# Tail of the layer: block selection woven into the dense expert pass, gathered experts turned into generators with their stages interleaved, and pool order adjusted

A Trainium2 kernel in Tile, reviewed for correctness before it was run.

## The reference

~~~python
import math
import jax, jax.numpy as jnp
from jax import lax
import numpy as np
D_MODEL = 1024
BATCH = 1
SEQ = 1024
DEPTH = 1
CHUNK = 64
Q_BLOCK = 128
EPS = 1e-6
DIFF_HEADS = 8
DIFF_DH = 64
DIFF_W = DIFF_HEADS * 2 * DIFF_DH
CH_HEADS = 8
CH_DH = 64
CH_W = CH_HEADS * CH_DH
CH_LEFT = 8
REL_CLIP = 128
PEER_HEADS = 8
PEER_NKEYS = 128
PEER_NEXP = PEER_NKEYS * PEER_NKEYS
PEER_DKEY = 128
PEER_TOPK = 16
PEER_BLOCK = 128
IN_SIZES = (DIFF_W, DIFF_W, DIFF_W, CH_W, CH_W, CH_W, D_MODEL, D_MODEL)
IN_COLS = sum(IN_SIZES)
IN_SPLITS = tuple(int(s) for s in np.cumsum(IN_SIZES)[:-1])
kernel_name = "hybrid_diffattn_chunkattn_peer"
def rmsnorm(x, w):
    xf = x.astype(jnp.float32)
    y = xf * lax.rsqrt(jnp.mean(xf * xf, axis=-1, keepdims=True) + EPS)
    return (y * w.astype(jnp.float32)).astype(x.dtype)
def alibi_slopes(n_heads):
    return jnp.exp2(-8.0 * jnp.arange(1, n_heads + 1, dtype=jnp.float32) / n_heads)
def diff_attention(q, k, v, lq1, lk1, lq2, lk2, subln_w, lam_init):
    B, S = q.shape[0], q.shape[1]
    nqb = S // Q_BLOCK
    f32 = jnp.float32
    lam = (jnp.exp(jnp.sum(lq1.astype(f32) * lk1.astype(f32)))
           - jnp.exp(jnp.sum(lq2.astype(f32) * lk2.astype(f32))) + lam_init)
    k1, k2 = k[..., 0, :], k[..., 1, :]
    qb = jnp.moveaxis(q.reshape(B, nqb, Q_BLOCK, DIFF_HEADS, 2, DIFF_DH), 1, 0)
    slopes = alibi_slopes(DIFF_HEADS)
    kpos = jnp.arange(S, dtype=jnp.int32)
    scale = DIFF_DH ** -0.5
    def block(args):
        qblk, bi = args
        qpos = bi * Q_BLOCK + jnp.arange(Q_BLOCK, dtype=jnp.int32)
        dist = jnp.abs(qpos[:, None] - kpos[None, :]).astype(f32)
        bias = -slopes[:, None, None] * dist
        allowed = (kpos[None, :] // CHUNK) <= (qpos[:, None] // CHUNK)
        def probs(qq, kk):
            s = jnp.einsum('bqhd,bkhd->bhqk', qq, kk).astype(f32) * scale + bias
            return jax.nn.softmax(jnp.where(allowed, s, -jnp.inf), axis=-1)
        a = probs(qblk[..., 0, :], k1) - lam * probs(qblk[..., 1, :], k2)
        return jnp.einsum('bhqk,bkhe->bqhe', a.astype(v.dtype), v)
    o = lax.map(block, (qb, jnp.arange(nqb, dtype=jnp.int32)))
    o = jnp.moveaxis(o, 0, 1).reshape(B, S, DIFF_HEADS, 2 * DIFF_DH)
    o = rmsnorm(o, subln_w) * (1.0 - lam_init)
    return o.reshape(B, S, DIFF_W)
def chunk_attention(q, k, v, rel_table):
    B, S = q.shape[0], q.shape[1]
    nc = S // CHUNK
    band = (CH_LEFT + 1) * CHUNK
    f32 = jnp.float32
    qc = q.reshape(B, nc, CHUNK, CH_HEADS, CH_DH)
    pad = ((0, 0), (CH_LEFT * CHUNK, 0), (0, 0), (0, 0))
    kp = jnp.pad(k, pad).reshape(B, nc + CH_LEFT, CHUNK, CH_HEADS, CH_DH)
    vp = jnp.pad(v, pad).reshape(B, nc + CH_LEFT, CHUNK, CH_HEADS, CH_DH)
    kb = jnp.concatenate([kp[:, j:j + nc] for j in range(CH_LEFT + 1)], axis=2)
    vb = jnp.concatenate([vp[:, j:j + nc] for j in range(CH_LEFT + 1)], axis=2)
    r = jnp.arange(band, dtype=jnp.int32)
    qi = jnp.arange(CHUNK, dtype=jnp.int32)
    rel = qi[:, None] - r[None, :] + CH_LEFT * CHUNK
    bias = rel_table[:, jnp.clip(rel, -REL_CLIP, REL_CLIP) + REL_CLIP].astype(f32)
    valid = (jnp.arange(nc, dtype=jnp.int32)[:, None] * CHUNK - CH_LEFT * CHUNK + r[None, :]) >= 0
    s = jnp.einsum('bcqhd,bckhd->bhcqk', qc, kb).astype(f32) * (CH_DH ** -0.5) + bias[:, None]
    s = jnp.where(valid[:, None, :], s, -jnp.inf)
    p = jax.nn.softmax(s, axis=-1)
    o = jnp.einsum('bhcqk,bckhd->bcqhd', p.astype(v.dtype), vb)
    return o.reshape(B, S, CH_W)
def peer(xn, wq, keys, u, v):
    B, S, D = xn.shape
    xt = xn.reshape(-1, PEER_BLOCK, D)
    f32 = jnp.float32
    def block(xb):
        q = (xb @ wq).reshape(PEER_BLOCK, PEER_HEADS, 2, PEER_DKEY // 2)
        s1 = jnp.einsum('thd,hnd->thn', q[:, :, 0], keys[:, 0]).astype(f32)
        s2 = jnp.einsum('thd,hnd->thn', q[:, :, 1], keys[:, 1]).astype(f32)
        v1, i1 = lax.top_k(s1, PEER_TOPK)
        v2, i2 = lax.top_k(s2, PEER_TOPK)
        cand = (v1[..., :, None] + v2[..., None, :]).reshape(PEER_BLOCK, PEER_HEADS, PEER_TOPK * PEER_TOPK)
        sc, ci = lax.top_k(cand, PEER_TOPK)
        e = (jnp.take_along_axis(i1, ci // PEER_TOPK, axis=-1) * PEER_NKEYS
             + jnp.take_along_axis(i2, ci % PEER_TOPK, axis=-1))
        g = jax.nn.softmax(sc, axis=-1)
        ue = u[e]
        ve = v[e]
        hid = jnp.einsum('thkd,td->thk', ue, xb).astype(f32)
        a = (jax.nn.gelu(hid, approximate=False) * g).astype(xb.dtype)
        return jnp.einsum('thk,thkd->td', a, ve)
    return lax.map(block, xt).reshape(B, S, D)
def setup_inputs(seed: int = 0) -> dict:
    key = jax.random.key(seed)
    ks = jax.random.split(key, 20)
    n = jax.random.normal
    f32 = jnp.float32
    L, D = DEPTH, D_MODEL
    return {
        "x": n(ks[0], (BATCH, SEQ, D), f32),
        "norm1_w": 1.0 + 0.02 * n(ks[1], (L, D), f32),
        "w_in": n(ks[2], (L, D, IN_COLS), f32) * D ** -0.5,
        "b_gate": 0.01 * n(ks[3], (L, 2 * D), f32),
        "diff_lq1": 0.1 * n(ks[4], (L, DIFF_DH), f32),
        "diff_lk1": 0.1 * n(ks[5], (L, DIFF_DH), f32),
        "diff_lq2": 0.1 * n(ks[6], (L, DIFF_DH), f32),
        "diff_lk2": 0.1 * n(ks[7], (L, DIFF_DH), f32),
        "diff_subln_w": 1.0 + 0.02 * n(ks[8], (L, 2 * DIFF_DH), f32),
        "chunk_rel_bias": 0.1 * n(ks[9], (L, CH_HEADS, 2 * REL_CLIP + 1), f32),
        "w_branch_diff": n(ks[10], (L, DIFF_W, D), f32) * DIFF_W ** -0.5,
        "w_branch_chunk": n(ks[11], (L, CH_W, D), f32) * CH_W ** -0.5,
        "w_out": n(ks[12], (L, D, D), f32) * D ** -0.5,
        "norm2_w": 1.0 + 0.02 * n(ks[13], (L, D), f32),
        "peer_wq": n(ks[14], (L, D, PEER_HEADS * PEER_DKEY), f32) * D ** -0.5,
        "peer_keys": n(ks[15], (L, PEER_HEADS, 2, PEER_NKEYS, PEER_DKEY // 2), f32) * (PEER_DKEY // 2) ** -0.5,
        "peer_u": n(ks[16], (L, PEER_NEXP, D), f32) * D ** -0.5,
        "peer_v": n(ks[17], (L, PEER_NEXP, D), f32) * D ** -0.5,
        "final_norm_w": 1.0 + 0.02 * n(ks[18], (D,), f32),
    }
def reference(x, norm1_w, w_in, b_gate, diff_lq1, diff_lk1, diff_lq2, diff_lk2, diff_subln_w,
              chunk_rel_bias, w_branch_diff, w_branch_chunk, w_out, norm2_w, peer_wq, peer_keys,
              peer_u, peer_v, final_norm_w):
    B, S, D = x.shape
    h = x
    for l in range(DEPTH):
        lam_init = 0.8 - 0.6 * math.exp(-0.3 * l)
        xn = rmsnorm(h, norm1_w[l])
        proj = xn @ w_in[l]
        qd, kd, vd, qc, kc, vc, gd, gc = jnp.split(proj, IN_SPLITS, axis=-1)
        o_d = diff_attention(qd.reshape(B, S, DIFF_HEADS, 2, DIFF_DH),
                             kd.reshape(B, S, DIFF_HEADS, 2, DIFF_DH),
                             vd.reshape(B, S, DIFF_HEADS, 2 * DIFF_DH),
                             diff_lq1[l], diff_lk1[l], diff_lq2[l], diff_lk2[l], diff_subln_w[l], lam_init)
        o_c = chunk_attention(qc.reshape(B, S, CH_HEADS, CH_DH), kc.reshape(B, S, CH_HEADS, CH_DH),
                              vc.reshape(B, S, CH_HEADS, CH_DH), chunk_rel_bias[l])
        g_d = jax.nn.sigmoid(gd + b_gate[l, :D])
        g_c = jax.nn.sigmoid(gc + b_gate[l, D:])
        merged = g_d * (o_d @ w_branch_diff[l]) + g_c * (o_c @ w_branch_chunk[l])
        h = h + merged @ w_out[l]
        h = h + peer(rmsnorm(h, norm2_w[l]), peer_wq[l], peer_keys[l], peer_u[l], peer_v[l])
    return rmsnorm(h, final_norm_w)
_drawn_inputs = setup_inputs
def setup_inputs(seed=0):
    import zlib
    import numpy as np
    out = dict(_drawn_inputs(seed))
    spreads = {}
    factors = {'norm1_w': 3.607,
     'b_gate': 8.0,
     'diff_lk1': 4.352,
     'diff_lq2': 4.58,
     'diff_subln_w': 6.741,
     'chunk_rel_bias': 8.0,
     'norm2_w': 8.0,
     'peer_wq': 4.093,
     'peer_keys': 4.087,
     'peer_u': 4.519,
     'peer_v': 4.069,
     'final_norm_w': 2.907}
    for name, (base, spread) in spreads.items():
        noise = np.random.default_rng([zlib.crc32(name.encode()), seed]).standard_normal(out[name].shape)
        drawn = base * np.exp(spread * noise) if base else spread * noise
        out[name] = __import__('jax').numpy.asarray(drawn.astype(out[name].dtype))
    for name, factor in factors.items():
        out[name] = (out[name] * factor).astype(out[name].dtype)
    return out
~~~

## The kernel before

This version passed the check below.

Parts that the change does not touch are left out, as marked.

~~~python
from contextlib import ExitStack
import concourse.bass as bass
import concourse.tile as tile
from concourse import mybir
from concourse._compat import with_exitstack
F32 = mybir.dt.float32
F32R = mybir.dt.float32r
BF16 = mybir.dt.bfloat16
I32 = mybir.dt.int32
U32 = mybir.dt.uint32
AF = mybir.ActivationFunctionType
OP = mybir.AluOpType
P = 128
D = 1024
S = 1024
NB = S // P
KC = D // P
H = 8
EPS = 1e-6
BIG = 1.0e30
LAM_INIT = 0.2
TK = 16
NCH = 128
QD, KD, VD, QC, KCT, VC, GATE = 0, 8, 16, 24, 28, 32, 36
GROUPS = [[0, 1], [2, 3, 4, 5, 6, 7]]
DBLK = [2, 3, 4, 5]
SBLK = [0, 1, 6, 7]
ND = len(DBLK)
DT = ND * P
VBUFS = 4
RBUFS = 2
ABUFS = 4
TB = 32
JG = 4
PBUFS = 4
LAG = 1
GLAG = 2
GACT = 2
W1N = 46
HALVES = (slice(0, 64), slice(64, 128))
WBUFS = 3
GBUFS = 5
def weave(main, n, *sides):
    at = [0] * len(sides)
    i = 0
    for _ in main:
        i += 1
        for k, (g, m) in enumerate(sides):
            while at[k] < m * min(i, n) // n:
                next(g, None)
                at[k] += 1
    for g, _ in sides:
        for _ in g:
            pass
def chain(*gens):
    for g in gens:
        yield from g
@with_exitstack
def layer_kernel(ctx, tc, x, w1, w_in, b_gate, lq1, lk1, lq2, lk2, subln, rel,
                 w_bd, w_bc, w_out, w2, wq, keyst, u, v, ut, wf, identd, dmd, iotad, out):
    nc = tc.nc
    PSUM = bass.MemoryType.PSUM
    con = ctx.enter_context(tc.tile_pool(name="con", bufs=1))
    gp = ctx.enter_context(tc.tile_pool(name="gath", bufs=GBUFS))
    sms = ctx.enter_context(tc.tile_pool(name="sms", bufs=2))
    wp = ctx.enter_context(tc.tile_pool(name="wp", bufs=2))
    yza = ctx.enter_context(tc.tile_pool(name="yza", bufs=1))
    tkp = ctx.enter_context(tc.tile_pool(name="tkp", bufs=1))
    drp = ctx.enter_context(tc.tile_pool(name="dr", bufs=1, space=bass.MemoryType.DRAM))
    def load(pool, shape, src, name):
        t = pool.tile(shape, F32, name=name)
        nc.sync.dma_start(t, src)
        return t
    ident = load(con, [P, P], identd, "ident")
    iota = con.tile([P, P], F32, name="iota")
    sub = con.tile([P, 1], F32, name="sub")
    hbg = con.tile([P, 16], F32, name="hbg")
    w1c = load(con, [P, KC], w1, "w1c")
    iotaj = con.tile([P, TK, TK], BF16, name="iotaj")
    xn2d = [drp.tile([P, D], F32, name=f"xn2d{b}") for b in range(NB)]
    hd = [drp.tile([P, D], F32, name=f"hd{b}") for b in range(NB)]
    gdr = [drp.tile([P, NCH, TB], F32, name=f"gdr{i}") for i in range(DT // TB)]
    rst = {}
    ond = [drp.tile([P, 4 * P], F32, name=f"ond{h}") for h in range(H)]
    ocd = [drp.tile([P, 4 * P], F32, name=f"ocd{h}") for h in range(4)]
    cst = con.tile([P, 3], F32, name="cst")
    for i, c in enumerate((EPS, -0.5 * EPS, 1.5)):
        nc.vector.memset(cst[:, i:i + 1], c)
    def rsqrt(pool, ss, n, inv):
        m = ss.shape[0]
        kw = {} if n == 1 else {"bufs": 1}
        r0 = pool.tile([P, n], F32, name="nr0", tag=f"nr0{n}", **kw)[:m, :n]
        hm = pool.tile([P, n], F32, name="nhm", tag=f"nhm{n}", **kw)[:m, :n]
        q = pool.tile([P, n], F32, name="nq", tag=f"nq{n}", **kw)[:m, :n]
        r = pool.tile([P, n], F32, name="nr", tag=f"nr{n}", **kw)[:m, :n]
        nc.scalar.activation(hm, ss, AF.Identity, bias=cst[:m, 1:2], scale=-0.5 * inv)
        nc.scalar.activation(r0, ss, AF.Abs_reciprocal_sqrt, bias=cst[:m, 0:1], scale=inv)
        nc.scalar.activation(q, r0, AF.Square)
        if n == 1:
            nc.scalar.activation(q, q, AF.Identity, bias=cst[:m, 2:3], scale=hm)
            nc.scalar.activation(r, q, AF.Copy, scale=r0)
        else:
            nc.vector.tensor_mul(q, q, hm)
            nc.vector.scalar_tensor_tensor(r, q, 1.5, r0, op0=OP.add, op1=OP.mult)
        return r
    def split(raw, hi, lo):
        nc.scalar.copy(hi, raw)
        nc.vector.tensor_sub(lo, raw, hi.bitcast(F32))
    def mm3(o, w, xx, K):
        last = 3 * K - 1
# ... lines 111 to 116 left out
    fc = fstack.enter_context(tc.tile_pool(name="fcon", bufs=1))
    sm = fstack.enter_context(tc.tile_pool(name="sm", bufs=4))
    psp = fstack.enter_context(tc.tile_pool(name="ps", bufs=2, space=PSUM))
    dm = fc.tile([P, S], F32, name="dm")
    nlam = fc.tile([P, 1], F32, name="nlam")
    nbias = fc.tile([P, H, 256], F32, name="nbias")
    far = fc.tile([P, 384], F32, name="far")
    def setup():
# ... lines 125 to 132 left out
        for i, (a, b) in enumerate(((lq1, lk1), (lq2, lk2))):
            ta = sm.tile([P, 64], F32, name="lama", tag="lama", bufs=1)
            tb = sm.tile([P, 64], F32, name="lamb", tag="lamb", bufs=1)
            nc.sync.dma_start(ta, a.to_broadcast([P, 64]))
            nc.sync.dma_start(tb, b.to_broadcast([P, 64]))
            sacc = fc.tile([P, 1], F32, name=f"lams{i}")
            nc.vector.scalar_tensor_tensor(ta, ta, 1.0, tb, op0=OP.mult, op1=OP.mult, accum_out=sacc)
            e = fc.tile([P, 1], F32, name=f"lame{i}")
            nc.scalar.activation(e, sacc, AF.Exp)
            es.append(e)
        nc.vector.tensor_sub(nlam, es[1], es[0])
        nc.vector.tensor_scalar(nlam, nlam, -LAM_INIT, None, op0=OP.add)
        nc.vector.memset(far, 0.0)
        nc.vector.memset(far[64:128, 0:64], BIG)
        tfd = drp.tile([H, P, 384], F32, name="tfd")
        for h in range(0, H, 2):
            rb = gp.tile([P, D], F32, name="rb", tag="ge")[:, :768].rearrange("p (h f) -> p h f", h=2)
            nc.sync.dma_start(rb[:, :, 127:384], bass.AP(tensor=rel.tensor, offset=rel.offset + 257 * h,
                                                         ap=[[0, P], [257, 2], [1, 257]]))
            cb = sm.tile([P, 2], F32, name="cb", tag="cb")
# ... lines 153 to 158 left out
    def wtile(src, K=KC):
        raw = wp.tile([P, KC, P], F32, name="wr", tag="wr", bufs=WBUFS)[:, :K, :]
        nc.sync.dma_start(raw, src)
        hi = wp.tile([P, KC, P], F32R, name="wh", tag="wh")[:, :K, :]
        lo = wp.tile([P, KC, P], F32R, name="wl", tag="wl")[:, :K, :]
        split(raw, hi, lo)
        return hi, lo
    def transposes(srcs):
        o = psp.tile([P, 512], F32, name="tr", tag="tr")
# ... lines 168 to 173 left out
    def norm1(gi, xp):
        T = len(GROUPS[gi]) * P
        xh = xp.tile([P, KC, T], F32R, name="xh", tag="xh")
        xl = xp.tile([P, KC, T], F32R, name="xl", tag="xl")
        for i, b in enumerate(GROUPS[gi]):
            xt = wp.tile([P, KC, P], F32, name="xt", tag="wr", bufs=WBUFS).rearrange("p a b -> p (a b)")
            nc.sync.dma_start(xt, x[b * P:(b + 1) * P, :])
            xs = wp.tile([P, KC, P], F32, name="xs", tag="wl").rearrange("p a b -> p (a b)")
            ss = sm.tile([P, 1], F32, name="ss", tag="ss")
# ... lines 183 to 185 left out
            for g in range(2):
                o = transposes([xs[:, (4 * g + j) * P:(4 * g + j + 1) * P] for j in range(4)])
                for j in range(4):
# ... lines 189 to 192 left out
                    nc.vector.scalar_tensor_tensor(lo, oj, w1c[:, c:c + 1], hi.bitcast(F32), op0=OP.mult, op1=OP.subtract)
            yield
        dn[gi].x = (xh, xl)
    class Dense:
        def __init__(self, gi, stp):
            self.gi = gi
            self.stp = stp
            self.x = None
            T = self.T = len(GROUPS[gi]) * P
            for dst, n, nm in ((kd, 8, "kd"), (qd, 8, "qd"), (kc, 4, "kc"), (qc, 4, "qc"), (gd, 16, "gd")):
                dst[gi] = [drp.tile([P, T], F32, name=f"{nm}{gi}_{i}") for i in range(n)]
            vd[gi] = [drp.tile([T, P], F32, name=f"vd{gi}_{i}") for i in range(8)]
            vc[gi] = [drp.tile([T, P], F32, name=f"vc{gi}_{i}") for i in range(4)]
# ... lines 206 to 217 left out
        def upto(self, n):
            while self.done < min(n, len(self.steps)):
                self.steps[self.done]()
                self.done += 1
        def run(self):
            while self.done < len(self.steps):
                self.upto(self.done + 1)
                yield
        def proj(self, ct):
            w = wtile(w_in[ct])
            for c in range(0, self.T, 512):
                n = min(512, self.T - c)
                o = psp.tile([P, 512], F32, name="mm", tag="mm")[:, :n]
                mm3(o, w, [t[:, :, c:c + n] for t in self.x], KC)
                yield c, n // P, o
        def stage(self, n):
            return self.stp.tile([P, 512], F32, name="st", tag="st", bufs=3)[:, :n * P]
# ... lines 235 to 252 left out
    def attention(wk, LM, gi, blocks, tr, need, put_d, put_c):
        nb = len(blocks)
        T = nb * P
        t0 = (blocks[0] - GROUPS[gi][0]) * P
        def kv_load(ksrc, vsrc, qsrc, kb0):
            kt = wk.tile([P, LM], F32, name="kt", tag="kt")
            vt = wk.tile([P, LM // P, P], F32, name="vt", tag="vt")
            qt = wk.tile([P, T], F32, name="qt", tag="qt")
            for g2 in range(gi + 1):
                ob = GROUPS[g2][0]
                s0 = max(kb0, ob)
                e0 = min(blocks[-1] + 1, ob + len(GROUPS[g2]))
                if s0 >= e0:
                    continue
                nc.sync.dma_start(kt[:, (s0 - kb0) * P:(e0 - kb0) * P], ksrc[g2][:, (s0 - ob) * P:(e0 - ob) * P])
                nc.sync.dma_start(vt[:, s0 - kb0:e0 - kb0, :],
                                  vsrc[g2][(s0 - ob) * P:(e0 - ob) * P, :].rearrange("(n p) f -> p n f", p=P))
            nc.sync.dma_start(qt, qsrc[:, t0:t0 + T])
            return kt, vt, qt
        def sc_tile():
            return psp.tile([P, 512], F32, name="sc", tag="sc", bufs=3)
        def pv_tile():
            return psp.tile([P, 512], F32, name="pv", tag="pv", bufs=1)
        ssh = wk.tile([P, H * nb], F32, name="ssh", tag="ssh")
        ohs = {}
        scr = wk.tile([P, P], BF16, name="scr", tag="scr", bufs=1)
        kv = {}
        def softmax_in(todo):
            mns = [None] * len(todo)
            for n in range(len(todo[0][2])):
                os = []
# ... lines 284 to 288 left out
                for i, (q, k, pieces, pt, scale) in enumerate(todo):
                    k0, k1, bias = pieces[n]
                    d = k0 - pieces[0][0]
                    mn = sm.tile([P, 1], F32, name="mn", tag="mn", bufs=8)
                    nc.vector.tensor_tensor_reduce(pt[:, d:d + k1 - k0], os[i][:, :k1 - k0], bias, scale,
                                                   3.0e38 if mns[i] is None else mns[i], OP.add, OP.min, mn)
                    mns[i] = mn
            zs = []
            for i, (q, k, pieces, pt, scale) in enumerate(todo):
                d = pieces[-1][1] - pieces[0][0]
                z = sm.tile([P, 1], F32, name="z", tag="z", bufs=8)
# ... lines 300 to 302 left out
        def pv(pt, n, vt, v0):
            o = pv_tile()
            for c in range(0, n, 4):
                c1 = min(n, c + 4)
                t = transposes([pt[:, j * P:(j + 1) * P] for j in range(c, c1)])
                aT = wk.tile([P, min(4, LM // P), P], F32, name="aT", tag="aT", bufs=3)
# ... lines 309 to 312 left out
        def diff_a(h, i, qb):
# ... lines 314 to 320 left out
            pm = [wk.tile([P, LM], F32, name=f"p{m}", tag="p", bufs=PBUFS) for m in range(2)]
            Z = softmax_in([(qt[rs, i * P:(i + 1) * P], kt[rs], pieces, pt, 2.0 ** -(h + 1))
                            for rs, pt in zip(HALVES, pm)])
            rz1 = sm.tile([P, 1], F32, name="rz1", tag="rz1")
            rz2 = sm.tile([P, 1], F32, name="rz2", tag="rz2")
            f = sm.tile([P, 1], F32, name="f", tag="f")
# ... lines 327 to 330 left out
            if i % tr == 0:
                ohs[h] = wk.tile([P, tr, P], F32, name="oh", tag="oh")
# ... lines 333 to 342 left out
        def diff_end():
            r = rsqrt(sm, ssh, nb * H, 1.0 / P)
            t = psp.tile([P, 512], F32, name="tr", tag="tr")
            nc.tensor.transpose(t[:nb * H, :P], r, ident)
            rt = wk.tile([nb * H, P], F32, name="rt", tag="rt", bufs=1)
            nc.scalar.copy(rt, t[:nb * H, :P])
            rd = drp.tile([nb * H, P], F32, name=f"rst{blocks[0]}")
# ... lines 350 to 353 left out
        def chunk_a(hp, i, qb):
# ... lines 355 to 358 left out
            if i % tr == 0:
                och[hp] = wk.tile([P, tr, P], F32, name="och", tag="oh")
# ... lines 361 to 365 left out
            pts = [wk.tile([P, LM], F32, name=f"pc{m}", tag="p", bufs=PBUFS) for m in range(2)]
# ... lines 367 to 375 left out
            for z in softmax_in(todo):
                rz = sm.tile([P, 1], F32, name="rz", tag="rzc", bufs=8)
# ... lines 378 to 391 left out
        for h in range(H):
            for i, qb in enumerate(blocks):
                push(diff_a(h, i, qb))
                yield
        n = 0
        for hp in range(4):
            for i, qb in enumerate(blocks):
                push(chunk_a(hp, i, qb))
                n += 1
                if n == LAG + 1:
                    diff_end()
                yield
        while pend:
            pend.pop(0)()
    def merge(mp, gi, blocks, yz, on, ocx):
        nb = len(blocks)
        T = nb * P
        t0 = (blocks[0] - GROUPS[gi][0]) * P
        tg = blocks[0] * P
        def mm(src, xx, K=KC):
            w = wp.tile([P, KC, P], F32, name="wr", tag="wr", bufs=WBUFS)[:, :K, :]
            nc.sync.dma_start(w, src)
            o = psp.tile([P, 512], F32, name="mm", tag="mm")[:, :T]
# ... lines 415 to 417 left out
        rb = mp.tile([P, KC, T], F32, name="rb", tag="xr")
# ... lines 419 to 421 left out
        w2b = mp.tile([P, D], F32, name="w2b", tag="w2b")
        nc.sync.dma_start(w2b, w2.to_broadcast([P, D]))
        mT = mp.tile([P, KC, T], F32, name="mT", tag="mT")
        xr = mp.tile([P, nb, D], F32, name="xr", tag="xr")
        nc.sync.dma_start(xr, x[tg:tg + T, :].rearrange("(n p) f -> p n f", p=P))
        for c in range(KC):
            g12 = mp.tile([P, 2 * T], F32, name="g12", tag="gq", bufs=2)
# ... lines 429 to 435 left out
            nc.vector.tensor_add(mT[:, c, :], g1, g2)
            yield
        keyT = yz.tile([P, H, P], F32, name="keyT", tag="z")
        nc.sync.dma_start(keyT, keyst)
        for c in range(KC):
            o = mm(w_out[c], mT)
            s = mp.tile([P, T], F32, name="st", tag="st", bufs=2)
# ... lines 443 to 445 left out
            nc.vector.tensor_add(dst, dst, cols4(t, nb))
            yield
        x2 = yz.tile([P, KC, T], F32, name="x2", tag="y")
        for i, b in enumerate(blocks):
            xs = mp.tile([P, D], F32, name="xs", tag="mT")
            ss = sm.tile([P, 1], F32, name="ss", tag="ss")
            nc.sync.dma_start(hd[b], xr[:, i, :])
            nc.scalar.activation(xs, xr[:, i, :], AF.Square, accum_out=ss)
            r = rsqrt(sm, ss, 1, 1.0 / D)
            nc.vector.scalar_tensor_tensor(xs, xr[:, i, :], r, w2b, op0=OP.mult, op1=OP.mult)
            nc.sync.dma_start(xn2d[b], xs)
            for g in range(2):
                o = transposes([xs[:, (4 * g + j) * P:(4 * g + j + 1) * P] for j in range(4)])
                nc.scalar.copy(x2[:, 4 * g:4 * g + 4, i * P:(i + 1) * P], cols4(o, 4))
            yield
        for b in blocks:
            top1[b] = (tkp.tile([P, 2, H, TK], F32, name="vv", tag="vv", bufs=2),
                       tkp.tile([P, 2, H, TK], U32, name="iu", tag="iu", bufs=2))
        for h in range(H):
            o = mm(wq[h], x2)
            s = mp.tile([P, T], F32, name="st", tag="st", bufs=2)
            nc.scalar.copy(s, o)
            q = mp.tile([P, 2 * T], F32, name="qs", tag="gq", bufs=2)
            for m in range(2):
                o = psp.tile([P, 512], F32, name="sc", tag="sc", bufs=3)
# ... lines 471 to 474 left out
            for m in range(2):
                for i, b in enumerate(blocks):
                    k = m * nb + i
                    top16(q[:, k * P:(k + 1) * P], top1[b][0][:, m, h, :], top1[b][1][:, m, h, :])
            yield
    top1 = {}
    def top16(src, val, idx):
# ... lines 482 to 486 left out
    def choose(yz, b):
        def pt(shape, name, dt=F32):
            return tkp.tile(shape, dt, name=name, tag="tk" + name)
        vv, iu = top1[b]
        cand = yz.tile([P, H, 112], F32, name="cand", tag="z")
# ... lines 492 to 494 left out
        nc.vector.tensor_tensor(cand[:, :, 64:112].rearrange("p h (a b) -> p h a b", a=12),
                                vv[:, 0, :, 4:16].unsqueeze(3).to_broadcast([P, H, 12, 4]),
                                vv[:, 1, :, 0:4].unsqueeze(2).to_broadcast([P, H, 12, 4]), op=OP.add)
        yield
        sv = pt([P, H, TK], "sv")
        ci = pt([P, H, TK], "ci", U32)
        for h in range(H):
            top16(cand[:, h], sv[:, h, :], ci[:, h, :])
            if h % 2:
                yield
        pf = pt([P, H, TK], "pf")
        nc.scalar.copy(pf, ci)
        s4u = pt([P, H, TK], "s4u", U32)
        s2u = pt([P, H, TK], "s2u", U32)
        nc.vector.tensor_scalar(s4u, ci, 4, None, op0=OP.logical_shift_right)
        nc.vector.tensor_scalar(s2u, ci, 2, None, op0=OP.logical_shift_right)
        s4 = pt([P, H, TK], "s4")
        s2 = pt([P, H, TK], "s2")
# ... lines 513 to 520 left out
        nc.vector.tensor_sub(pos[:, 1], pf, s4)
        yield
        sel = con.tile([P, 2, H, TK], F32, name="sel", tag="sel", bufs=2)
        HH = H // 2
        for m in range(2):
            for hs in (slice(0, HH), slice(HH, H)):
                ohib = yz.tile([P, 2, HH, TK, TK], BF16, name="ohib", tag="y")
# ... lines 528 to 533 left out
                while n > 1:
                    nc.vector.tensor_add(oh[:, :, 0:n, :], oh[:, :, 0:n, :], oh[:, :, n:2 * n, :])
                    n //= 2
                nc.vector.tensor_add(sel[:, m, hs], oh[:, :, 0, :], oh[:, :, 1, :])
            yield
        g = con.tile([P, H, TK], F32, name="g", tag=f"g{b}" if b in SBLK else "g")
        nc.vector.tensor_sub(g, sv, sv[:, :, 0:1].to_broadcast([P, H, TK]))
# ... lines 541 to 545 left out
        if b in DBLK:
            it4 = con.tile([P, 4, P], F32, name="it4", tag="it4", bufs=2)
            t = transposes([sel[:, 0].rearrange("p a b -> p (a b)"), sel[:, 1].rearrange("p a b -> p (a b)"),
                            g.rearrange("p a b -> p (a b)")])
            nc.scalar.copy(it4[:, 0:3, :], cols4(t, 3))
            nc.scalar.activation(it4[:, 3, :], t[:, 2 * P:3 * P], AF.Copy, scale=-1.0)
            dsel[b] = it4
        if b in SBLK:
            ef = pt([P, H, TK], "row")
            nc.vector.scalar_tensor_tensor(ef, sel[:, 0], 128.0, sel[:, 1], op0=OP.mult, op1=OP.add)
            ei = con.tile([P, H * TK], I32, name="ei", tag=f"ei{b}")
            nc.vector.tensor_copy(ei, ef.rearrange("p a b -> p (a b)"))
            idx_of[b] = (ei, g)
        yield
    def gates(gk, segs):
        pend = []
        gst = None
        for k0 in segs:
            it4 = dsel[DBLK[k0]]
            for t in range(0, P, 4):
                if t % TB == 0:
                    gst = gk.tile([P, NCH, TB], F32, name="gst", tag="gst", bufs=2)
                o2 = gk.tile([P, 4, P], F32, name="o2", tag="o2", bufs=GLAG + 1)
                nc.vector.tensor_tensor(o2, iota.unsqueeze(1).to_broadcast([P, 4, P]),
                                        it4[:, 1, t:t + 4].unsqueeze(2).to_broadcast([P, 4, P]), op=OP.is_equal)
                o1 = gk.tile([P, 4, P], F32, name="o1", tag="o1", bufs=GLAG + 1)
                for k in range(4):
                    tk = slice(t + k, t + k + 1)
                    if k < GACT:
                        sq = gk.tile([P, P], F32, name="sq", tag="sq", bufs=2)
                        nc.scalar.activation(sq, iota, AF.Square, bias=it4[:, 0, tk], scale=-1.0)
                        nc.scalar.activation(o1[:, k, :], sq, AF.Relu, bias=it4[:, 2, tk], scale=it4[:, 3, tk])
                    else:
                        nc.vector.tensor_scalar(o1[:, k, :], iota, it4[:, 0, tk], it4[:, 2, tk],
                                                op0=OP.is_equal, op1=OP.mult)
                def later(n=k0 * P + t, t=t, o1=o1, o2=o2, gst=gst):
                    o = psp.tile([P, 512], F32, name="gg", tag="tr")
                    for k in range(4):
                        nc.tensor.matmul(o[:, k * P:(k + 1) * P], o2[:, k, :], o1[:, k, :], start=True, stop=True)
                    tt = t % TB
                    nc.scalar.copy(gst[:, :, tt:tt + 4].rearrange("p i t -> p t i"), cols4(o, 4))
                    if tt == TB - 4:
                        nc.sync.dma_start(gdr[n // TB], gst)
                pend.append(later)
                if len(pend) > GLAG:
                    pend.pop(0)()
                yield
        for f in pend:
            f()
    def dense_experts():
        T = DT
        with ExitStack() as st:
            dk = st.enter_context(tc.tile_pool(name="dk", bufs=2))
            smd = st.enter_context(tc.tile_pool(name="smd", bufs=2))
            xh = dk.tile([P, KC, T], F32R, name="x2h", bufs=1)
            xl = dk.tile([P, KC, T], F32R, name="x2l", bufs=1)
            with tc.tile_pool(name="dps0", bufs=2, space=PSUM) as pt:
                for i, b in enumerate(DBLK):
                    xs = wp.tile([P, KC, P], F32, name="xd", tag="wr", bufs=WBUFS).rearrange("p a b -> p (a b)")
                    nc.sync.dma_start(xs, xn2d[b])
                    for g in range(2):
                        o = pt.tile([P, 512], F32, name="trd", tag="trd")
                        for j in range(4):
                            nc.tensor.transpose(o[:, j * P:(j + 1) * P], xs[:, (4 * g + j) * P:(4 * g + j + 1) * P], ident)
                        dst = (slice(None), slice(4 * g, 4 * g + 4), slice(i * P, (i + 1) * P))
                        split(cols4(o, 4), xh[dst], xl[dst])
            pd = st.enter_context(tc.tile_pool(name="dps", bufs=1, space=PSUM))
            acc = [[pd.tile([P, 512], F32, name=f"acc{i}{hf}") for hf in range(2)] for i in range(3)]
            rest = dk.tile([P, D], F32, name="rest", bufs=1)
            nc.sync.dma_start(rest, hd[DBLK[3]])
            def second(j, a, b):
                for x, y in ((0, 0), (0, 1), (1, 0)):
                    kw = dict(start=(j == 0 and x == y), stop=(j == NCH - 1 and x == 1))
                    for i in range(3):
                        for hf in range(2):
                            nc.tensor.matmul(acc[i][hf], a[x][:, i * P:(i + 1) * P], b[y][:, hf * 512:hf * 512 + 512], **kw)
            def fourth(hf, chunks):
                o = pd.tile([P, 512], F32, name="acc3", tag="acc3")
                cs = slice(hf * 512, hf * 512 + 512)
                todo = [(a[x], b[y]) for _, a, b in chunks for x, y in ((0, 0), (0, 1), (1, 0))]
                for n, (aa, bb) in enumerate(todo):
                    nc.tensor.matmul(o, aa[:, 3 * P:4 * P], bb[:, cs], start=(n == 0), stop=(n == len(todo) - 1))
                nc.vector.tensor_add(rest[:, cs], rest[:, cs], o)
            def sums(chunks):
                two = len(chunks) == 2
                if two:
                    fourth(0, chunks)
                second(*chunks[-1])
                if two:
                    fourth(1, chunks)
                    chunks.clear()
            chunks = []
            new = None
            for j in range(NCH):
                uw = wtile(ut[j])
                vr = dk.tile([P, D], F32, name="vr", tag="vr", bufs=RBUFS)
                nc.sync.dma_start(vr, v[j * P:(j + 1) * P, :])
                vh = dk.tile([P, D], F32R, name="vh", tag="vh", bufs=VBUFS)
                vl = dk.tile([P, D], F32R, name="vl", tag="vl", bufs=VBUFS)
                for hf in range(2):
                    cs = slice(hf * 512, hf * 512 + 512)
                    split(vr[:, cs], vh[:, cs], vl[:, cs])
                if j % JG == 0:
                    gj = dk.tile([P, T // TB, JG, TB], F32, name="gj", tag="gj")
                    for i in range(T // TB):
                        nc.sync.dma_start(gj[:, i], gdr[i][:, j:j + JG, :])
                ph = pd.tile([P, 512], F32, name="ph", tag="ph")
                mm3(ph, uw, (xh, xl), KC)
                ge = dk.tile([P, T], F32, name="ge", tag="ge")
                nc.scalar.activation(ge, ph, AF.Gelu)
                nc.vector.tensor_mul(ge.rearrange("p (n t) -> p n t", t=TB), ge.rearrange("p (n t) -> p n t", t=TB),
                                     gj[:, :, j % JG, :])
                ah = dk.tile([P, T], F32R, name="ah", tag="ah", bufs=ABUFS)
                al = dk.tile([P, T], F32R, name="al", tag="al", bufs=ABUFS)
                split(ge, ah, al)
                if new:
                    chunks.append(new)
                    sums(chunks)
                new = (j, (ah, al), (vh, vl))
            def last(tag, src):
                t = wp.tile([P, KC, P], F32, name="last", tag=tag).rearrange("p a b -> p (a b)")
                nc.sync.dma_start(t, src)
                return t
            hxs = [last("wh", hd[b]) for b in DBLK[:2]]
            wfb = last("wl", wf.to_broadcast([P, D]))
            chunks.append(new)
            sums(chunks)
            for i, b in enumerate(DBLK):
                hx = rest
                if i < 3:
                    if i < 2:
                        hx = hxs[i]
                    else:
                        hx = dk.tile([P, D], F32, name="hx", tag="vr", bufs=RBUFS)
                        nc.sync.dma_start(hx, hd[b])
                    for hf in range(2):
                        dst = hx[:, hf * 512:(hf + 1) * 512]
                        nc.vector.tensor_add(dst, dst, acc[i][hf])
                sq = wp.tile([P, KC, P], F32, name="sq", tag="wr", bufs=WBUFS).rearrange("p a b -> p (a b)")
                final(hx, sq, smd, b * P, wfb)
    def final(acc, sq, pool, t0, wfb):
        n = acc.shape[0]
        ss = pool.tile([P, 1], F32, name="ssf", tag="ssf")[:n]
        nc.scalar.activation(sq, acc, AF.Square, accum_out=ss)
        r = rsqrt(pool, ss, 1, 1.0 / D)
        nc.vector.scalar_tensor_tensor(acc, acc, r, wfb[:n], op0=OP.mult, op1=OP.mult)
        nc.sync.dma_start(out[t0:t0 + n, :], acc)
    def experts(b):
        ei, g = idx_of[b]
        K = P
        xs = gp.tile([P, D], F32, name="xs2", tag="xs2", bufs=1)
        nc.sync.dma_start(xs, xn2d[b])
        acc = gp.tile([P, D], F32, name="acc", tag="acc", bufs=1)
        nc.sync.dma_start(acc, hd[b])
        g = g.rearrange("p a b -> p (a b)")
        hid = gp.tile([P, P], F32, name="hid", tag="hid", bufs=1)[:, :K]
        junk = gp.tile([P, D], BF16, name="junk", tag="junk", bufs=1)
        def gather(src, k):
            t = gp.tile([P, D], F32, name="ge", tag="ge")
            nc.gpsimd.indirect_dma_start(out=t, out_offset=None, in_=src,
                                         in_offset=bass.IndirectOffsetOnAxis(ap=ei[:, k:k + 1], axis=0))
            return t
        for k in range(K):
            t = gather(u, k)
            nc.vector.scalar_tensor_tensor(junk, t, 1.0, xs, op0=OP.mult, op1=OP.mult, accum_out=hid[:, k:k + 1])
        a = gp.tile([P, P], F32, name="a", tag="a", bufs=1)[:, :K]
        nc.scalar.activation(a, hid, AF.Gelu)
        nc.vector.tensor_mul(a, a, g)
        for k in range(K):
            t = gather(v, k)
            nc.vector.scalar_tensor_tensor(acc, t, a[:, k:k + 1], acc, op0=OP.mult, op1=OP.add)
        wfb = gp.tile([P, D], F32, name="wfb", tag="ge")
        nc.sync.dma_start(wfb, wf.to_broadcast([P, D]))
        final(acc, junk, sms, b * P, wfb)
    dn = [None, None]
    ons = {}
    def outputs(yz, T):
        return (yz.tile([P, KC, T], F32, name="on", tag="y"), yz.tile([P, 4, T], F32, name="ocx", tag="z"))
    def att_one(wk, b, yz):
        on, ocx = ons[b] = outputs(yz, P)
        yield from attention(wk, 2 * P, 0, [b], 1, lambda h: dn[0].upto(3 * h + 3),
                             lambda h, i, t: nc.scalar.activation(on[:, h, :], t, AF.Copy, scale=sub),
                             lambda h, i, t: nc.scalar.copy(ocx[:, h, :], t))
    def att_pair(wk, k, yz):
        on, ocx = ons[k] = outputs(yz, 2 * P)
        yield from attention(wk, (2 * k + 2) * P, 1, [2 * k, 2 * k + 1], 2, lambda h: dn[1].upto(3 * h + 3),
                             lambda h, i, t: nc.scalar.activation(on[:, h, :], t, AF.Copy, scale=sub),
                             lambda h, i, t: nc.scalar.copy(ocx[:, h, :], t))
    def att_rest(wk):
        def put(dst, i, t, scale):
            s = wk.tile([P, 2 * P], F32, name="oT", tag="oT")
            nc.scalar.activation(s, t, AF.Copy, scale=scale)
            nc.sync.dma_start(dst[:, i * P:(i + 2) * P], s)
        yield from attention(wk, S, 1, [4, 5, 6, 7], 2, lambda h: None,
                             lambda h, i, t: put(ond[h], i, t, sub),
                             lambda h, i, t: put(ocd[h], i, t, 1.0))
    def mop(k, mp, yz):
        on, ocx = outputs(yz, 2 * P)
        cs = slice((k - 2) * 2 * P, (k - 1) * 2 * P)
        for dst, src in ((on, ond), (ocx, ocd)):
            for h in range(len(src)):
                nc.sync.dma_start(dst[:, h, :], src[h][:, cs])
        yield from merge(mp, 1, [2 * k, 2 * k + 1], yz, on, ocx)
    def sel(blocks, yz):
        for b in sorted(blocks, key=lambda b: b not in DBLK):
            yield from choose(yz, b)
    def run(g):
        for _ in g:
            pass
    def pool(name):
        return tc.tile_pool(name=name, bufs=1)
    def wpool(name):
        return tc.tile_pool(name=name, bufs=2)
    with pool("x1") as x1, pool("stp") as stp:
        dn[1] = Dense(1, stp)
        dn[0] = Dense(0, stp)
        with pool("yz1") as yz1, wpool("at0") as wk:
            with pool("x0") as x0:
                run(norm1(0, x0))
                dn[0].upto(3)
                setup()
                dn[0].upto(6)
                weave(att_one(wk, 0, yza), 13, (dn[0].run(), 46))
            with pool("mp0") as mp:
                weave(merge(mp, 0, [0], yza, *ons[0]), 25, (att_one(wk, 1, yz1), 13))
                run(sel([0], yza))
                weave(merge(mp, 0, [1], yz1, *ons[1]), 25, (norm1(1, x1), 6))
            run(sel([1], yz1))
        with wpool("at1") as wk:
            dn[1].upto(6)
            weave(att_pair(wk, 1, yza), 25, (dn[1].run(), 46))
    with pool("yzb") as yzb, pool("mp") as mp:
        d1 = [k for k in range(ND) if DBLK[k] < 4]
        d2 = [k for k in range(ND) if DBLK[k] >= 4]
        with wpool("at2") as wk:
            weave(att_rest(wk), 49, (chain(merge(mp, 1, [2, 3], yza, *ons[1]), sel([2, 3], yza)), W1N))
        with pool("gk") as gk:
            weave(mop(2, mp, yzb), 26, (gates(gk, d1), 32 * len(d1)))
            weave(mop(3, mp, yza), 26, (chain(sel([4, 5], yzb), gates(gk, d2)), 18 + 32 * len(d2)))
    fstack.close()
    run(sel([6, 7], yza))
    dense_experts()
    for b in SBLK:
        experts(b)
def kernel(**inputs):
    import numpy as _np
    import concourse.bacc as _bacc
    import concourse.tile as _tile
    from concourse import mybir as _mybir
    from concourse.bass_utils import run_bass_kernel_spmd as _run
    i = {k: _np.asarray(a) for k, a in inputs.items()}
    def tiles(w):
        k, n = w.shape
        return w.reshape(k // 128, 128, n // 128, 128).transpose(2, 1, 0, 3)
    tok = _np.arange(128)[:, None]
    pos = _np.arange(1024)[None, :] - 896
    dmask = _np.abs(tok - pos).astype(_np.float32)
    dmask[0:64, 960:1024] = 1.0e30
    arrs = [
        ("x", i["x"][0]),
        ("w1", i["norm1_w"][0].reshape(8, 128).T),
        ("w_in", tiles(i["w_in"][0])),
        ("b_gate", i["b_gate"][0].reshape(16, 128).T),
        ("lq1", i["diff_lq1"]), ("lk1", i["diff_lk1"]), ("lq2", i["diff_lq2"]), ("lk2", i["diff_lk2"]),
        ("subln", i["diff_subln_w"].reshape(128, 1)),
        ("rel", i["chunk_rel_bias"][0][:, ::-1]),
        ("w_bd", tiles(i["w_branch_diff"][0])), ("w_bc", tiles(i["w_branch_chunk"][0])),
        ("w_out", tiles(i["w_out"][0])),
        ("w2", i["norm2_w"]),
        ("wq", tiles(i["peer_wq"][0])),
        ("keyst", i["peer_keys"][0].transpose(1, 3, 0, 2).reshape(128, 8, 128)),
        ("u", i["peer_u"][0]), ("v", i["peer_v"][0]),
        ("ut", i["peer_u"][0].reshape(128, 128, 8, 128).transpose(0, 3, 2, 1)),
        ("wf", i["final_norm_w"].reshape(1, 1024)),
        ("ident", _np.eye(128, dtype=_np.float32)),
        ("dm", dmask),
        ("iota", _np.tile(_np.arange(128, dtype=_np.float32), (128, 1))),
    ]
    nc = _bacc.Bacc("TRN2", target_bir_lowering=False, num_devices=1)
    arrays, args = {}, []
    for name, a in arrs:
        a = _np.ascontiguousarray(a)
        arrays[f"in_{name}_dram"] = a
        args.append(nc.dram_tensor(f"in_{name}_dram", a.shape, _mybir.dt.from_np(a.dtype), kind="ExternalInput").ap())
    args.append(nc.dram_tensor("out_0_dram", (1024, 1024), _mybir.dt.float32, kind="ExternalOutput").ap())
# ... lines 831 to 835 left out
~~~

## The change

The change hides the remaining top-16 selection for blocks 6 and 7 under the dense expert loop by passing `sel([6, 7], yza)` as a side generator and advancing it three steps per trip. The gathered experts become generators that yield after the `u` phase and halfway through the `v` phase. This lets block 6's `u` gathers and dot products fill the time between the two halves of block 1's `v` accumulation. The `v` weights are now split in one full-width pair of instructions instead of two halves, and `wp` is opened after `yza` and `tkp`.

~~~diff
--- before.py
+++ after.py
@@ -62,11 +62,11 @@
     PSUM = bass.MemoryType.PSUM
     con = ctx.enter_context(tc.tile_pool(name="con", bufs=1))
     gp = ctx.enter_context(tc.tile_pool(name="gath", bufs=GBUFS))
     sms = ctx.enter_context(tc.tile_pool(name="sms", bufs=2))
-    wp = ctx.enter_context(tc.tile_pool(name="wp", bufs=2))
     yza = ctx.enter_context(tc.tile_pool(name="yza", bufs=1))
     tkp = ctx.enter_context(tc.tile_pool(name="tkp", bufs=1))
+    wp = ctx.enter_context(tc.tile_pool(name="wp", bufs=2))
     drp = ctx.enter_context(tc.tile_pool(name="dr", bufs=1, space=bass.MemoryType.DRAM))
     def load(pool, shape, src, name):
         t = pool.tile(shape, F32, name=name)
         nc.sync.dma_start(t, src)
@@ -591,9 +591,9 @@
                     pend.pop(0)()
                 yield
         for f in pend:
             f()
-    def dense_experts():
+    def dense_experts(side, per):
         T = DT
         with ExitStack() as st:
             dk = st.enter_context(tc.tile_pool(name="dk", bufs=2))
             smd = st.enter_context(tc.tile_pool(name="smd", bufs=2))
@@ -641,11 +641,9 @@
                 vr = dk.tile([P, D], F32, name="vr", tag="vr", bufs=RBUFS)
                 nc.sync.dma_start(vr, v[j * P:(j + 1) * P, :])
                 vh = dk.tile([P, D], F32R, name="vh", tag="vh", bufs=VBUFS)
                 vl = dk.tile([P, D], F32R, name="vl", tag="vl", bufs=VBUFS)
-                for hf in range(2):
-                    cs = slice(hf * 512, hf * 512 + 512)
-                    split(vr[:, cs], vh[:, cs], vl[:, cs])
+                split(vr, vh, vl)
                 if j % JG == 0:
                     gj = dk.tile([P, T // TB, JG, TB], F32, name="gj", tag="gj")
                     for i in range(T // TB):
                         nc.sync.dma_start(gj[:, i], gdr[i][:, j:j + JG, :])
@@ -661,8 +659,10 @@
                 if new:
                     chunks.append(new)
                     sums(chunks)
                 new = (j, (ah, al), (vh, vl))
+                for _ in range(per):
+                    next(side, None)
             def last(tag, src):
                 t = wp.tile([P, KC, P], F32, name="last", tag=tag).rearrange("p a b -> p (a b)")
                 nc.sync.dma_start(t, src)
                 return t
@@ -694,10 +694,8 @@
         ei, g = idx_of[b]
         K = P
         xs = gp.tile([P, D], F32, name="xs2", tag="xs2", bufs=1)
         nc.sync.dma_start(xs, xn2d[b])
-        acc = gp.tile([P, D], F32, name="acc", tag="acc", bufs=1)
-        nc.sync.dma_start(acc, hd[b])
         g = g.rearrange("p a b -> p (a b)")
         hid = gp.tile([P, P], F32, name="hid", tag="hid", bufs=1)[:, :K]
         junk = gp.tile([P, D], BF16, name="junk", tag="junk", bufs=1)
         def gather(src, k):
@@ -707,16 +705,22 @@
             return t
         for k in range(K):
             t = gather(u, k)
             nc.vector.scalar_tensor_tensor(junk, t, 1.0, xs, op0=OP.mult, op1=OP.mult, accum_out=hid[:, k:k + 1])
+        yield
+        acc = gp.tile([P, D], F32, name="acc", tag="acc", bufs=1)
+        nc.sync.dma_start(acc, hd[b])
         a = gp.tile([P, P], F32, name="a", tag="a", bufs=1)[:, :K]
         nc.scalar.activation(a, hid, AF.Gelu)
         nc.vector.tensor_mul(a, a, g)
         for k in range(K):
+            if k == K // 2:
+                yield
             t = gather(v, k)
             nc.vector.scalar_tensor_tensor(acc, t, a[:, k:k + 1], acc, op0=OP.mult, op1=OP.add)
         wfb = gp.tile([P, D], F32, name="wfb", tag="ge")
         nc.sync.dma_start(wfb, wf.to_broadcast([P, D]))
+        junk = gp.tile([P, D], BF16, name="junk", tag="junk", bufs=1)
         final(acc, junk, sms, b * P, wfb)
     dn = [None, None]
     ons = {}
     def outputs(yz, T):
@@ -782,12 +786,16 @@
         with pool("gk") as gk:
             weave(mop(2, mp, yzb), 26, (gates(gk, d1), 32 * len(d1)))
             weave(mop(3, mp, yza), 26, (chain(sel([4, 5], yzb), gates(gk, d2)), 18 + 32 * len(d2)))
     fstack.close()
-    run(sel([6, 7], yza))
-    dense_experts()
-    for b in SBLK:
-        experts(b)
+    dense_experts(sel([6, 7], yza), 3)
+    e0, e1, e6, e7 = (experts(b) for b in SBLK)
+    run(e0)
+    next(e1)
+    next(e1)
+    next(e6)
+    for e in (e1, e6, e7):
+        run(e)
 def kernel(**inputs):
     import numpy as _np
     import concourse.bacc as _bacc
     import concourse.tile as _tile
~~~

## The check

The check is the build for the chip, then a run in the instruction-level simulator with its race detector on. The run must end, and the outputs must be finite and agree with the reference within bounds. The ways it can end:

A. it passes
B. a data race: two accesses to the same memory (SBUF, PSUM or DRAM) that nothing orders, a PSUM bank conflict among them
C. a semaphore race: a wait that different increments can meet, or an increment or clear that is not ordered with a wait and can change what the wait sees
D. deadlock or hang: instructions wait on each other for ever, whether the build finds the cycle, the simulator stops, or the run times out
E. NaN or inf turns up in an output or on the way
F. wrong values: finite, but they differ from the reference by more than the check allows
G. a read of memory that was never written or still holds another tile's data, or an access out of bounds
H. the build refuses the kernel: no space, an operand or instruction that the hardware rules do not allow, or a check of the builder such as low-precision accumulation
I. the chip stops the program with an error

## The review, before the run

**Single-slot buffers in `experts`.** This is the riskiest area, because two blocks are now alive at once. The emission order is all of e0, e1 through its `u` phase, e1 through `v` 0..63, e6 through its `u` phase, the rest of e1, the rest of e6, then e7. For each tag with `bufs=1`, the slot wait points only backward in program order if every access to the old tile comes before the first write of the next one.
- `xs2`: e1 reads it only in the `u` loop, so e6's load comes after the last read.
- `hid`: e1's last read is `nc.scalar.activation(a, hid, AF.Gelu)`, in e1's second stage and before e6 starts. e6's `hid` then lives across the rest of e1, which allocates no `hid`.
- `acc` and `a`: both are created after the first `yield`. e6 stops at that yield, so e1's pair stays live through `v` 64..127 and `final`. e6 creates its own only after e1 has ended.
- `junk`: the order is e1 `u`, e6 `u`, e1 `final`, e6 `final`. The added `junk = gp.tile(...)` before `final` gives e1 a fresh tile, so it does not write through one whose slot e6 took over.
- `ge` (five slots): each gather is consumed by the next vector instruction. `wfb` is loaded and used by `final` before the next block in the sequence allocates.

Each slot wait therefore points only backward in program order, and no cycle over slots was found.

**Generator driving.** `e0, e1, e6, e7 = (experts(b) for b in SBLK)` unpacks four generators. Their bodies are lazy, so `idx_of[b]` is read only when each is first advanced, after `dense_experts` returns. The second `next(e1)` stops at `k == K // 2`, before that gather, and `run(e1)` resumes with k = 64. No k is skipped or repeated.

**Side work in the dense loop.** `choose` yields once after `cand`, four times in the head loop, once after `pos`, twice in the `m` loop and once at the end. That makes 9 per block and 18 in all, which agrees with the 18 in the earlier `weave`. At three per trip the work ends by j = 5 of 128. Later `next(side, None)` calls do nothing, and `idx_of[6]` and `idx_of[7]` are set in time.

**PSUM.** `dps` holds six accumulators, `acc3` and `ph`, which is all eight banks of the PSUM page in the Trainium skill. `choose` calls `transposes`, and so the closed `psp`, only under `if b in DBLK`. Blocks 6 and 7 are not in that list, so the side work needs no bank.

**Closed pools.** The old code already ran this selection after `fstack.close()`. The visible tiles come from `con`, `tkp` and `yza`, none of which the dense pass allocates from. The left-out lines of `choose` and `top16` cannot be read. A temporary from a closed pool there would now run beside `dk`, but it should already have failed before.

**Selection state.** `vv` and `iu` have two slots, and blocks 6 and 7 are their last users. `sel` has two slots, while `g6`, `g7`, `ei6` and `ei7` have their own tags and survive until the gathers.

**Space.** No tag, shape or slot count changed. `dk` is about 112 KiB and the standing pools about 90 KiB, near the roughly 208 KiB the SBUF page allows. The sum and the peak match the passing version. Moving `wp` only permutes bases among pools that live for the whole kernel.

**Split of `vr`.** `split(vr, vh, vl)` covers the same 1024 columns with the same rounding and subtraction. `wtile` already splits 1024 elements per partition at once. Both matmul halves now wait on whole-tile writes, which is only coarser.

**DRAM.** The `hd[b]` load moves later and its writer, in `merge`, is unchanged. Output rows are disjoint per block.

**Numerics.** Accumulation order within each block is unchanged. Mixing Exp with Gelu costs table loads only; the ScalarE activation page says the compiler places a load before each activation that needs one.

The place that deserves the least trust is the e1/e6 overlap on one-slot tags, chiefly `junk`. The reallocation closes it.

Chances: A 91%, B 2%, C 1%, D 2%, E 0.5%, F 1%, G 1.5%, H 1%, I 0%.
Forecast: A

## The result

The version passed the check. It also gave the right result on a Trainium2 chip.

## An earlier try

An earlier version of this change deadlocked:

~~~text
DeadlockException: Deadlock detected!
Tile acc_30346 (needed by I-30347, InstDMACopy from kernel.py::711) is waiting for a slot of tag 'acc' (without tag= or offset=, a tile's tag is its name) of pool 'gath' (bufs=1); all of that tag's slots are held by acc_29042.
Tile xs2_31006 (needed by I-31007, InstDMACopy from kernel.py::697) is waiting for a slot of tag 'xs2' (without tag= or offset=, a tile's tag is its name) of pool 'gath' (bufs=1); all of that tag's slots are held by xs2_29367.
Tile ge_29396 (needed by I-29399, InstDMACopy from kernel.py::703) is waiting for a slot of tag 'ge' (without tag= or offset=, a tile's tag is its name) of pool 'gath' (bufs=5); all of that tag's slots are held by ge_29371, ge_29376, ge_29381, ge_29386, ge_29391.
Tile junk_29370 (needed by I-29375, InstTensorScalarPtr from kernel.py::708) is waiting for a slot of tag 'junk' (without tag= or offset=, a tile's tag is its name) of pool 'gath' (bufs=1); all of that tag's slots are held by junk_28401.
If the tiles on a line above must be live at the same time, raise bufs= for their tag or give some of them another tag.
  line 838, in kernel: with _tile.TileContext(nc, schedule_with_timeline_sim=True) as tc:
~~~

From that version to this one:

~~~diff
--- before.py
+++ after.py
@@ -713,18 +713,19 @@
         nc.scalar.activation(a, hid, AF.Gelu)
         nc.vector.tensor_mul(a, a, g)
         for k in range(K):
             if k == K // 2:
                 yield
             t = gather(v, k)
             nc.vector.scalar_tensor_tensor(acc, t, a[:, k:k + 1], acc, op0=OP.mult, op1=OP.add)
         wfb = gp.tile([P, D], F32, name="wfb", tag="ge")
         nc.sync.dma_start(wfb, wf.to_broadcast([P, D]))
+        junk = gp.tile([P, D], BF16, name="junk", tag="junk", bufs=1)
         final(acc, junk, sms, b * P, wfb)
     dn = [None, None]
     ons = {}
     def outputs(yz, T):
         return (yz.tile([P, KC, T], F32, name="on", tag="y"), yz.tile([P, 4, T], F32, name="ocx", tag="z"))
     def att_one(wk, b, yz):
         on, ocx = ons[b] = outputs(yz, P)
         yield from attention(wk, 2 * P, 0, [b], 1, lambda h: dn[0].upto(3 * h + 3),
                              lambda h, i, t: nc.scalar.activation(on[:, h, :], t, AF.Copy, scale=sub),
~~~

## Which parts matter

Each of these was run through the same check:

- the change without its part at lines 66 to 69 (from `wp = ctx.enter_context(tc.tile_pool(name="wp", bufs=2))`) of the kernel before: passed the check
- the change without its part at lines 698 to 711 (from `acc = gp.tile([P, D], F32, name="acc", tag="acc", bufs=1)`) of the kernel before: was refused by the build ("StopIteration:  /   line 839, in kernel: layer_kernel(tc, *args) /   line 793, in layer_kernel: next(e1)")

## Why

**Slots of the gathered experts.** This place decides the result. The emission order is: all of e0; e1's `u` phase; e1's `v` trips 0 to 63; e6's `u` phase; e1's `v` trips 64 to 127 and `final`; the rest of e6; e7.

The only printed difference between the deadlocked try and this version is the second `junk = gp.tile([P, D], BF16, name="junk", tag="junk", bufs=1)`, before `final`.

The tool's numbers fit that order. A gather trip in the `u` or `v` loop takes five numbers: `ge_29371` to `ge_29376`, with `I-29375` in line 708. From e1's first gather at 28402, 128 trips end at `acc_29042`. Four numbers follow (the load, the tile `a`, two instructions), then 64 `v` trips of five, which ends at `xs2_29367`. So `junk_28401` and `acc_29042` belong to e1, while `xs2_29367`, `junk_29370` and the five held `ge` tiles belong to e6.

In code order, e1's `junk_28401` comes first, then e6's `junk_29370`, then e1's `final`. In the earlier try `final` still used `junk_28401`.
- The holder's last access therefore lay after the waiter. e6's first product, `I-29375`, waited for `junk_28401`.
- e6's gathers of trips 0 to 4 filled the five `ge` slots. Their readers waited on `junk`, so `ge_29396`, trip 5, had no slot.
- e1's remaining gathers and its `wfb` share the tag `ge` and come later in code. They could not get a slot before e6's, so `final` never ran and never freed `junk_28401`.

The lines for `acc_30346` (e6) and `xs2_31006` (e7) follow from this stall.

With the new tile, e1's first `junk` ends in its `u` loop, e6's ends in its `u` loop, and only then does e1 take a third for `final`. Every wait points back to work already emitted.

**The other one-slot tags.** `hid` is safe because `nc.scalar.activation(a, hid, AF.Gelu)` stands before the yield at `if k == K // 2:`. It could not stand after that yield, since `v` trips 0 to 63 read the `a` that it writes. `xs` is last read in the `u` loop. `acc` and `a` are created after the first yield, so e6 does not ask for them until e1 has ended.

**Stage counts.** e1 needs two yields for its two `next(e1)` calls. Without the part at lines 698 to 711 only the halfway yield remains, so the second call runs e1 to its end and raises `StopIteration`. That run shows the first yield is needed. It does not test the move of `acc` by itself; whether `acc` could stay before the `u` loop is not run.

**Selection under the dense loop.** `choose` shows nine yields per block, 18 in all. Three steps per trip set both `idx_of` entries by j = 5. Nothing drains `side` after the loop, so far too few steps would leave `idx_of[7]` unset when e7 reads it (not run). The eight banks that the PSUM page of the Trainium skill gives are all in use: six accumulators, `acc3` and `ph`. Blocks 6 and 7 skip the `transposes` call, because it stands under `if b in DBLK`.

**The rest.** The version with `wp` left in its old place also passed, so the reorder is not needed for the check. `split(vr, vh, vl)` covers the same columns with the same element arithmetic; the two-half form beside the other changes was not run.

The evidence does not settle whether `junk` alone would stall if `ge` were not shared, nor how much time the interleaving saves.

## On a chip

The version also gave the right result on a Trainium2 chip, so for this run the values are not left open. A simulator pass does not show whether the gathers and the selection are really hidden under other work on the chip, and no timing is shown; this rests on the stated result and on nothing further shown.

## The review in hindsight

The forecast was right. The deciding step was to write out the emission order of the four generators and test each one-slot tag against it, ending in "Each slot wait therefore points only backward in program order, and no cycle over slots was found." It also picked the right weakest place, "the e1/e6 overlap on one-slot tags, chiefly `junk`".

One real flaw lies in the reason given for the new `junk`: "so it does not write through one whose slot e6 took over." e6 could not have taken that slot. A tile that `final` still accesses keeps its slot until then, so without the line e6 waits and the build reports a deadlock, as the earlier try did. The review pictured a stray write where the danger was a stall, and it did not work out that `ge`, with five slots and a fixed order, closes the cycle. This could be had from the code: e6's `u` loop stands before e1's `final`, and both phases draw on `ge`.

The count of 18 yields and the bank count of the dense loop hold.

## What to carry to other kernels

When straight-line stages are turned into interleaved generators, write down the new emission order. For every tag with few slots, check that the last access to an old tile comes before the first write that needs its slot. A scratch tile reused at the end of a stage is easy to miss: holding it across a yield made the next block wait on work emitted later, and a shared gather tag closed the cycle. Giving the late use its own tile of the same tag was enough here. Also count the yields against the explicit `next` calls, since one missing yield ended the build with `StopIteration`.
